# A change to a kernel

A Trainium2 kernel in raw Bass. Each change is traced through the code before it is run; then its result is given, and at the end why.

## The inputs

From the reference program:

~~~python
D_MODEL = 1024
BATCH = 1
SEQ = 256
DEPTH = 1
GDN_HEADS = 4
GDN_HEAD_DIM = 128
MLSTM_HEADS = 4
MLSTM_HEAD_DIM = 128
GDN_W = GDN_HEADS * GDN_HEAD_DIM
MLSTM_W = MLSTM_HEADS * MLSTM_HEAD_DIM
CONV_WIDTH = 4
GDN_CHUNK = 64
MLSTM_CHUNK = 64
PROJ_SIZES = (3 * GDN_W, GDN_W, GDN_HEADS, GDN_HEADS,
              2 * MLSTM_W, MLSTM_W, MLSTM_W, MLSTM_HEADS, MLSTM_HEADS)
PROJ_DIM = sum(PROJ_SIZES)
MEM_TOKENS = 256
XA_HEADS = 4
XA_HEAD_DIM = D_MODEL // XA_HEADS
PEER_HEADS = 8
PEER_N_KEYS = 128
PEER_N_EXPERTS = PEER_N_KEYS * PEER_N_KEYS
PEER_TOPK = 16
PEER_HALF = 128
PEER_QUERY_DIM = 2 * PEER_HALF
PEER_BLOCK = 128
NORM_EPS = 1e-6
DEPTH_2 = 2
N_A_LAYERS = DEPTH_2 // 2
N_B_LAYERS = DEPTH_2 - N_A_LAYERS
DN_ALPHA = (2.0 * DEPTH_2) ** 0.25
DN_BETA = (8.0 * DEPTH_2) ** -0.25
LN_EPS = 1e-5
FFN_DIM = int(math.ceil(8 * D_MODEL / 3 / 256)) * 256
SGU_HIDDEN = 4 * D_MODEL
SGU_HALF = SGU_HIDDEN // 2
SGU_GROUPS = 8
SGU_GROUP_DIM = SGU_HALF // SGU_GROUPS
def setup_inputs(seed=0):
    out = dict(first_inputs(seed))
    for name, value in second_inputs(seed + 1).items():
        if name != "x":
            out[name + "_2"] = value
    return out
def setup_inputs(seed=0):
    import zlib
    import numpy as np
    out = dict(_drawn_inputs(seed))
    spreads = {}
    factors = {'norm_mix_w': 5.847,
     'gdn_norm_w': 8.0,
     'mlstm_i_bias': 23.307,
     'mlstm_norm_w': 54.413,
     'norm_xa_w': 8.0,
     'norm_mem_w': 8.0,
     'norm_ffn_w': 64.0,
     'norm_final_w': 24.575,
     'rel_table_2': 3.962,
     'sgu_ln_g_2': 8.0,
     'sgu_ln_b_2': 51.489,
     'sgu_b_s_2': 4.709,
     'cmp_b1_2': 24.497}
    for name, (base, spread) in spreads.items():
        noise = np.random.default_rng([zlib.crc32(name.encode()), seed]).standard_normal(out[name].shape)
        drawn = base * np.exp(spread * noise) if base else spread * noise
        out[name] = jnp.asarray(drawn.astype(out[name].dtype))
    for name, factor in factors.items():
        out[name] = (out[name] * factor).astype(out[name].dtype)
    return out
~~~

## The kernel

This version passes the check below. Parts that the changes do not touch are left out, as marked.

~~~python
from contextlib import ExitStack, contextmanager
import numpy as np
import concourse.bass as bass
from concourse import mybir
F32 = mybir.dt.float32
U32 = mybir.dt.uint32
F32R = mybir.dt.float32r
ALU = mybir.AluOpType
ACT = mybir.ActivationFunctionType
AX_X = mybir.AxisListType.X
P = 128
D = 1024
SEQ = 256
TILES = SEQ // P
DC = D // P
COLS = 256
SLOT = DC * COLS
RING = 3
# ... lines 19 to 22 left out
HEADS = 4
# ... lines 24 to 28 left out
PEER_HEADS = 8
# ... lines 30 to 35 left out
SGU_GROUPS = 8
NH = 16
KVG = 4
HDIM = 64
CMP_LEN = 32
NCOLS = 116
CMP_STRIDE = 16
NCMP = SEQ // CMP_STRIDE - CMP_LEN // CMP_STRIDE + 1
SLOTS_KV = 6
# ... lines 45 to 81 left out
class Signals:
    def __init__(self, nc, ctx, size):
        self.pools = [[ctx.enter_context(nc.semaphore(f"stage_{'even' if n == 0 else 'odd'}_{m}"))
# ... lines 85 to 87 left out
    def new(self):
        self.taken += 1
        return self.pools[self.stage % 2][self.taken - 1]
# ... lines 91 to 105 left out
    def take(self, n):
        self.taken += n
        return self.taken - n
# ... lines 109 to 117 left out
    def rows(self, g):
        return self.ring[:, g % RING, :].rearrange("p (r n) -> p r n", r=2)
# ... lines 120 to 150 left out
        self.both = k.sb(ctx, name, [*shape[:-1], 2, shape[-1]], F32R)
        every = [slice(None)] * (len(shape) - 1)
        self.hi, self.lo = (self.both[(*every, q, slice(None))] for q in range(2))
    def at(self, *index):
        return self.hi[index], self.lo[index]
class Splitter:
    def __init__(self, k, ctx, g0, buffers=BUFFERS):
        self.k, self.g0, self.buffers = k, g0, buffers
        self.parts = k.split_parts
# ... lines 160 to 163 left out
        self.before = k.before
        self.high_done = k.sig.new()
        self.eaten = k.sig.new()
    def buffer(self, n):
        return (self.g0 + n) % self.buffers
    def high(self, act, n, i=0, per=0):
        if n < self.begun:
            return
        g, b = self.g0 + n, self.buffer(n)
        act.wait_ge(self.k.w.loaded[g % RING], 16 * (g // RING + per // RING * i + 1))
        if n >= self.buffers:
            act.wait_ge(self.eaten, n - self.buffers + 1 + per * i)
        elif self.before:
            act.wait_ge(*self.before.splits_eaten)
        for half in range(2):
            p = slice(half * SLOT // 2, (half + 1) * SLOT // 2)
            act.activation(self.parts[:, b, 0, p], self.k.w.slot(g)[:, p], ACT.Copy).then_inc(self.high_done, 1)
    def low(self, dve, n, i=0, per=0):
        if n < self.begun:
            return
        g, b = self.g0 + n, self.buffer(n)
        for half in range(2):
            p = slice(half * SLOT // 2, (half + 1) * SLOT // 2)
            dve.wait_ge(self.high_done, 2 * (n - self.begun) + half + 1 + 2 * per * i)
            ins = dve.tensor_tensor(self.parts[:, b, 1, p], self.k.w.slot(g)[:, p], self.parts[:, b, 0, p].bitcast(F32),
                                    ALU.subtract)
        ins.then_inc(self.k.w.used[g % RING], 1)
    def ready(self, pe, n, i=0, per=0):
        g = self.g0 + n
        pe.wait_ge(self.k.w.used[g % RING], g // RING + per // RING * i + 1)
# ... lines 194 to 197 left out
    def rows(self, n):
        return [self.parts[:, self.buffer(n), q, :].rearrange("p (r n) -> p r n", r=2) for q in range(2)]
    def finished(self, engine, n, i=0, per=0):
        engine.wait_ge(self.eaten, n + 1 + per * i)
class Beginning:
    def __init__(self, k, parts=None):
        self.k, self.g, self.parts = k, k.w.taken, parts
        self.b = self.g % BUFFERS
        k.begun, k.beginning = self.g, self
        self.high_done, self.half_done = (k.sig.new() for _ in range(2))
    def highs(self, act):
        for half in range(2):
            self.high(act, half)
    def lows(self, dve):
        for half in range(2):
            self.low(dve, half)
    def high(self, act, half):
        k, p = self.k, slice(half * SLOT // 2, (half + 1) * SLOT // 2)
        parts = k.split_parts if self.parts is None else self.parts
        act.wait_ge(k.w.loaded[self.g % RING], 16 * (self.g // RING + 1))
        act.activation(parts[:, self.b, 0, p], k.w.slot(self.g)[:, p], ACT.Copy).then_inc(self.high_done, 1)
    def low(self, dve, half):
        k, p = self.k, slice(half * SLOT // 2, (half + 1) * SLOT // 2)
        parts = k.split_parts if self.parts is None else self.parts
        dve.wait_ge(self.high_done, half + 1)
        ins = dve.tensor_tensor(parts[:, self.b, 1, p], k.w.slot(self.g)[:, p], parts[:, self.b, 0, p].bitcast(F32),
                                ALU.subtract)
        ins.then_inc(self.half_done if half == 0 else k.w.used[self.g % RING], 1)
class Before:
    def __init__(self, splits_eaten, highed=None, written=None, banks_read=(), parts=None, turn=None, ahead=0):
        self.splits_eaten, self.highed, self.written, self.banks_read = splits_eaten, highed, written, banks_read
        self.parts, self.turn, self.ahead = parts, turn, ahead
# ... lines 230 to 246 left out
def high_first(pe, before, out, operands, x_on_right, apart=False):
# ... lines 248 to 253 left out
    def high(j, chunks):
        for c in chunks:
            (lh, ll), (rh, rl) = operands(j, c)
            pe.matmul(out(j), lh, rh, start=(j if apart else 0) not in started, stop=False)
            started.add(j if apart else 0)
            if x_on_right:
                pe.matmul(out(j), ll, rh, start=False, stop=False)
            else:
                pe.matmul(out(j), lh, rl, start=False, stop=False)
# ... lines 263 to 298 left out
    return act.activation(dst, src, ACT.Copy, scale=scale)
# ... lines 300 to 303 left out
        self.nc, self.ctx, self.a = nc, ctx, a
# ... lines 305 to 308 left out
        self.before = None
        self.gains_free = None
        self.sig = Signals(nc, ctx, 68)
# ... lines 312 to 316 left out
        self.xT = Split(self, ctx, "x_transposed", [P, DC, SEQ])
# ... lines 318 to 329 left out
        self.psum = ctx.enter_context(nc.psum_tensor("banks", [P, 8, 512], F32))
    def sb(self, ctx, name, shape, dt=F32):
        self.names[name] = self.names.get(name, 0) + 1
        if self.names[name] > 1:
            name = f"{name}_{self.names[name]}"
        return ctx.enter_context(self.nc.sbuf_tensor(name, shape, dt))
    @contextmanager
    def lasting_splits(self, written=None):
# ... lines 338 to 361 left out
    def stream(self, sp):
        self.w.issue(sp, min(self.w.taken + RING, self.w.hold))
# ... lines 364 to 371 left out
def used_slot(engine, k, g, turn=None):
# ... lines 373 to 388 left out
        self.high, self.written = (k.sig.new() for _ in range(2))
# ... lines 390 to 410 left out
def turn_chunks(pe, k, src, tile, ready, first=0, normed=None, own=range(8)):
# ... lines 412 to 414 left out
        ins = pe.transpose(k.psum[:, first + 2 * tile + c // 4, c % 4 * P:(c % 4 + 1) * P], src[:, c * P:(c + 1) * P],
                           k.ident[:, :])
        if c % 4 == 3:
            ins.then_inc(ready, 1)
def stand_in(pe, k, n, bank=1):
    for _ in range(n):
        pe.matmul(k.psum[:, bank, 0:P], k.ident[:, :], k.ones[:, :], start=True, stop=True)
# ... lines 422 to 425 left out
    squared, rooted, recip, normed, banks = (k.sig.new() for _ in range(5))
    highs, lows = split_turned(k, 4, k.xT, banks, begun.high, begun.written)
    begin = Beginning(k)
# ... lines 429 to 464 left out
        self.banks, self.highed, self.written = (k.sig.new() for _ in range(3))
    def turn(self, pe, chunks):
        turn_chunks(pe, self.k, self.src, 1, self.banks, 4, None, chunks)
    def highs(self, act):
        for b in (2, 3):
            act.wait_ge(self.banks, b - 1)
            split_high(act, self.k.xT.hi[bank_part(b)], bank4(self.k, 4 + b)).then_inc(self.highed, 1)
    def lows(self, dve):
        for b in range(self.lows_from, 4):
            if b >= 2:
                dve.wait_ge(self.highed, b - 1)
            split_low(dve, self.k.xT.lo[bank_part(b)], bank4(self.k, 4 + b), self.k.xT.hi[bank_part(b)]).then_inc(self.written, 1)
# ... lines 477 to 483 left out
    def highs(act, at=0, end=4):
        for b in range(at, end):
            act.wait_ge(banks, b + 1)
            split_high(act, dst.hi[bank_part(b)], bank4(k, first + b)).then_inc(high, 1)
    def lows(dve, at=0, end=4):
        for b in range(at, end):
            dve.wait_ge(high, b + 1)
            split_low(dve, dst.lo[bank_part(b)], bank4(k, first + b), dst.hi[bank_part(b)]).then_inc(written, 1)
    return highs, lows
def split_banks(k, first, dst, banks, high, written):
    def highs(act):
        for b in range(4):
            act.wait_ge(banks, b + 1)
            split_high(act, dst.hi[:, 2 * b:2 * b + 2, :], bank2(k, first + b)).then_inc(high, 1)
    def lows(dve):
        for b in range(4):
            dve.wait_ge(high, b + 1)
            split_low(dve, dst.lo[:, 2 * b:2 * b + 2, :], bank2(k, first + b), dst.hi[:, 2 * b:2 * b + 2, :]
                      ).then_inc(written, 1)
# ... lines 503 to 506 left out
    g0 = k.w.take(len(items))
# ... lines 508 to 510 left out
        split = Splitter(k, ctx, g0)
# ... lines 512 to 611 left out
def rows_product(k, aT, slots, finish, load=None):
    g0 = k.w.take(slots)
    with ExitStack() as ctx, k.stage() as block:
        split = Splitter(k, ctx, g0)
# ... lines 616 to 646 left out
        own = slice(i * P, (i + 1) * P)
# ... lines 648 to 657 left out
        def take(dve):
            done(dve)
            for i in range(TILES):
                dve.tensor_tensor(dst[:, i, :], accumulated(k, i), dst[:, i, :], ALU.add).then_inc(added, 1)
# ... lines 662 to 667 left out
        copied = k.sig.new()
# ... lines 669 to 677 left out
KEYS_FIRST = (2, 3, 0, 1)
MIXER_PANELS = 16
def project_and_normalise(k, s, begun, bias, padded, memT):
    g0 = k.w.take(MIXER_PANELS)
    with ExitStack() as ctx, k.stage() as block:
        split = Splitter(k, ctx, g0)
# ... lines 684 to 693 left out
        weighed = root[:, :, :].rearrange("p a n -> p (a n)").rearrange("p (b c n) -> p b c n", b=4, c=4)
# ... lines 695 to 697 left out
        panel_read, narrow_landed, narrow_high, narrow_low, narrow_done, narrow_read = (k.sig.new() for _ in range(6))
        by_distance = k.sig.new()
        tapped, shaped, squared, sums, rooted, inverted, normed, scaled, gates_landed, expd, logs, cums, turned, copied, gstep = \
# ... lines 701 to 806 left out
            def take(m):
                split.finished(act, m)
                func = ACT.Silu if m in (10, 11) else ACT.Sigmoid if m >= 14 else ACT.Copy
                act.activation(destination(m), bank2(k, m % 4), func).then_inc(panel_read, 1)
# ... lines 811 to 972 left out
        diag, low, up, rowexp, A, Y, W, X = (mats(n) for n in
            ("gc_diagonal", "decay_low", "decay_up", "row_exp", "A", "AtW", "inv_T", "inv"))
        B = [mats(f"A_level_{b}") for b in range(2)]
        vb, kbg = mats("v_beta"), mats("k_beta_exp")
        col = k.sb(ctx, "gdn_columns", [P, 4, PAIRS])
        vs, ps, acts, pools, picked, multiplied, squared, Ys, updated = (k.sig.new() for _ in range(9))
        key_query, key_query_read, ahead_high, w_read = (k.sig.new() for _ in range(4))
        ahead = k.w.taken
# ... lines 981 to 1130 left out
def memory_and_recurrences(k, s, memT):
    V1 = HD + 1
    PANELS = 8
    b, bl_own = s.run[:, 1, 0, :], s.run[:, 1, 1, :]
    bl_all = s.total[:, 1, :]
    g0 = k.w.take(PANELS)
# ... lines 1137 to 1139 left out
        split = Splitter(k, ctx, g0, buffers=2)
# ... lines 1141 to 1145 left out
        S = [k.sb(ctx, f"gdn_state_{n}", [P, HEADS, HD]) for n in range(2)]
# ... lines 1147 to 1149 left out
        vs, ps, acts, pools, landed, gained, panel_done, panel_read = (k.sig.new() for _ in range(8))
        ws, outs, dstate, mouts, mdstate, vns, decayed, gds, mds, rd, mrd = (k.sig.new() for _ in range(11))
# ... lines 1152 to 1154 left out
        read, squares, gates = (s.go, s.mh), (diag, work), (s.z, s.mo)
        gl = s.glast[:, 0, :].rearrange("p (h n) -> p h n", h=HEADS)
        dec = s.glast[:, 1, :].rearrange("p (h n) -> p h n", h=HEADS)
        def spread(n):
            first = (3, 5, 3)[n]
            return k.psum[:, first:first + 2, :].rearrange("p b (a n) -> p (b a) n", n=P)
        def quad(bank, p=slice(0, P)):
            return k.psum[p, bank, :].rearrange("p (h d) -> p h d", h=HEADS)
        def two(bank, p=slice(0, P)):
# ... lines 1164 to 1272 left out
            def low(f):
                split.low(dve, f)
# ... lines 1275 to 1482 left out
        banks, high, written = (k.sig.new() for _ in range(3))
        gains_landed = k.sig.new()
        begin = Beginning(k)
# ... lines 1486 to 1515 left out
        k.before = Before((written, 4), (high, 4), (written, 4), parts=lambda m, i: TILES * (m // 2) + i + 1)
# ... lines 1517 to 1521 left out
        self.rows = k.sb(ctx, "bias_by_distance", [NH, DISTS])
class MixerState:
    def __init__(self, k, ctx):
        def sb(name, shape):
            return k.sb(ctx, name, shape)
# ... lines 1527 to 1531 left out
        self.gates = sb("gates", [P, TILES, 16])
# ... lines 1533 to 1536 left out
        self.total = sb("chunk_totals", [P, 2, HEADS * NCHUNK])
# ... lines 1538 to 1556 left out
    def mask(self, n):
        return self.consts[:, n, :]
# ... lines 1559 to 1565 left out
        scored, maxed, negated, expd, recip, scaled, turned, copied, mixed, high, written = (k.sig.new() for _ in range(11))
        highs, lows = split_banks(k, 4, k.xT, mixed, high, written)
        begin, before = Beginning(k), k.before
# ... lines 1569 to 1588 left out
            def mix(h):
                pe.wait_ge(copied, h + 1)
                for half in range(2):
                    for m in range(2):
                        lo = h * DH + half * P
                        ins = pe.matmul(k.psum[:, 4 + h, half * SEQ:(half + 1) * SEQ], v[:, m, lo:lo + P],
                                        probT[:, h, m, :], start=(m == 0), stop=(m == 1))
                ins.then_inc(mixed, 1)
# ... lines 1597 to 1640 left out
        k.before = Before((written, 4), (high, 4), (written, 4), parts=lambda m, i: m + 1)
# ... lines 1642 to 1667 left out
        def sb(name, *shape, dt=F32):
            return k.sb(ctx, name, [P, *shape], dt)
        self.qT = sb("peer_q_T", HALVES, SEQ)
# ... lines 1671 to 1684 left out
        self.gate = sb("picked_gates", TILES, PICKS)
# ... lines 1686 to 1688 left out
        self.k, self.g0 = k, g0
# ... lines 1690 to 1693 left out
        self.high_done, self.low_done, self.eaten = (k.sig.new() for _ in range(3))
        self.first = 2 * ((g0 + PEER_HEADS) % RING)
# ... lines 1696 to 1701 left out
        own = slice(half * D // 2, (half + 1) * D // 2)
# ... lines 1703 to 1712 left out
    def high(self, act, n, half):
        if half == 0:
            act.wait_ge(self.k.expert_landed[n % 6], 16 * (n // 6 + 1))
        if n >= 2:
            act.wait_ge(self.eaten, 2 * (n - 2) + half + 1)
        split_high(act, self.halves(n, half)[0], self.landing(n, half)).then_inc(self.high_done, 1)
    def low(self, dve, n, half):
        dve.wait_ge(self.high_done, 2 * n + half + 1)
        hi, lo = self.halves(n, half)
        split_low(dve, lo, self.landing(n, half), hi).then_inc(self.low_done, 1)
# ... lines 1723 to 1725 left out
GROUP = 4
# ... lines 1727 to 1734 left out
def pick_and_run_experts(k, room):
    g0 = k.w.take(PEER_HEADS)
    with ExitStack() as ctx, k.stage() as block:
        split = Splitter(k, ctx, g0)
# ... lines 1739 to 1748 left out
        begin = Beginning(k, room.next_splits)
        behind = TurnedBehind(k, room.normed_row, 2)
        gain_landed, squared, rooted, recip, normed, banks, highed = (k.sig.new() for _ in range(7))
# ... lines 1752 to 1955 left out
        def _(dve):
# ... lines 1957 to 1982 left out
            def head(h, between):
# ... lines 1984 to 2002 left out
                flat = lambda ap: ap[:, :, :, :].rearrange("p i s n -> p (i s n)")
# ... lines 2004 to 2038 left out
            for h in range(PEER_HEADS):
                most = 0 if h < FILL_FROM else 4 + per_head * (h - FILL_FROM)
                pauses = [0]
                def between():
                    slot = SLOT_LOWS.get((h, pauses[0]))
                    pauses[0] += 1
                    if slot is not None:
                        split.low(dve, slot)
                    elif h > FILL_FROM or pauses[0] > 10:
                        fill(most)
# ... lines 2049 to 2115 left out
    k.before = behind.before()
# ... lines 2117 to 2120 left out
class PostNorm:
    def __init__(self, k, ctx, split, gains, which, slots, final=False, squares=None, last=False):
# ... lines 2123 to 2144 left out
    def low(self, dve, b):
        dst = self.k.xT
        dve.wait_ge(self.highed, b + 1)
        split_low(dve, dst.lo[bank_part(b)], bank4(self.k, 4 + b), dst.hi[bank_part(b)]).then_inc(self.written, 1)
    def high(self, act, b):
        act.wait_ge(self.banks, b + 1)
        split_high(act, self.k.xT.hi[bank_part(b)], bank4(self.k, 4 + b)).then_inc(self.highed, 1)
    def vector(self, dve):
        k, gains, stat = self.k, self.gains, self.stat
# ... lines 2154 to 2156 left out
        for i in range(TILES):
            x = k.x[:, i, :]
            dve.wait_ge(self.tile_done, i + 1)
            dve.scalar_tensor_tensor(x, x, DN_ALPHA, accumulated(k, i), ALU.mult, ALU.add,
                                     accum_out=stat[:, 0, i:i + 1]).then_inc(self.summed, 1)
# ... lines 2162 to 2176 left out
    def scalar(self, act):
# ... lines 2178 to 2182 left out
        for i in range(TILES):
# ... lines 2184 to 2187 left out
            act.activation(self.sq[:, i, :], k.x[:, i, :], ACT.Square, bias=stat[:, 1, i:i + 1],
                           accum_out=stat[:, 2, i:i + 1]).then_inc(self.squared, 1)
# ... lines 2190 to 2201 left out
    def tensor(self, pe):
        if self.begin:
            turn_chunks(pe, self.k, self.k.x[:, 0, :], 0, self.banks, 4, self.normed)
            stand_in(pe, self.k, 3)
            if self.which != 0:
# ... lines 2207 to 2209 left out
                stand_in(pe, self.k, 4)
            if self.last:
                self.turn_last(pe, range(DC))
def down_tile(pe, k, aT, w, i, start, stop):
    own = slice(i * P, (i + 1) * P)
    for half in range(2):
        cols = slice(half * 512, (half + 1) * 512)
# ... lines 2217 to 2226 stand in the diff
            norm.load(sp)
            k.stream(sp)
            norm.store(sp)
        @block.tensor
        def _(pe):
            def tile(m, i):
                wh, wl = split.rows(m)
                for r in range(2):
# ... lines 2235 to 2241 stand in the diff
                split.before.part(pe, m, 1)
                tile(m, 1).then_inc(split.eaten, 1)
            for i in range(TILES):
                for m in (slots - 2, slots - 1):
                    split.ready(pe, m)
                    split.before.part(pe, m, i)
                    ins = tile(m, i)
                ins.then_inc(norm.tile_done, 1)
# ... lines 2250 to 2261 stand in the diff
        norm.ends()
class RmsNorm:
    def __init__(self, k, ctx, split, gain, gain_landed, slots, begin, rows):
        self.k, self.split, self.gain, self.gain_landed = k, split, gain, gain_landed
        self.xn = k.sb(ctx, "normed_rows", [P, TILES, D])
        self.rows = [self.xn[:, 0, :], self.xn[:, 1, :] if rows is None else rows]
# ... lines 2268 to 2274 left out
    def low(self, dve, b):
        dst = self.k.xT
        dve.wait_ge(self.highed, b + 1)
        split_low(dve, dst.lo[bank_part(b)], bank4(self.k, 4 + b), dst.hi[bank_part(b)]).then_inc(self.written, 1)
    def high(self, act, b):
        act.wait_ge(self.banks, b + 1)
        split_high(act, self.k.xT.hi[bank_part(b)], bank4(self.k, 4 + b)).then_inc(self.highed, 1)
# ... lines 2282 to 2303 left out
    def scalar(self, act):
        k, stat = self.k, self.stat
        def squares(i):
            act.wait_ge(self.added, i + 1)
            act.activation(self.rows[i], k.x[:, i, :], ACT.Square, accum_out=stat[:, 0, i:i + 1]).then_inc(self.squared, 1)
# ... lines 2309 to 2332 left out
def out_and_rms_norm(k, aT, slots, gain, gain_landed, begin, rows=None):
    g0 = k.w.take(slots)
    with ExitStack() as ctx, k.stage() as block:
# ... lines 2336 to 2341 left out
        def _(pe):
            def tile(m, i):
                wh, wl = split.rows(m)
# ... lines 2345 to 2378 left out
def swiglu(k, gains, which, final=False, compress=None):
    UNITS = FFN_DIM // COLS
# ... lines 2381 to 2384 left out
    g0 = k.w.take(3 * UNITS)
    with ExitStack() as ctx, k.stage() as block:
# ... lines 2387 to 2391 left out
        silus, gated, highs, lows = (k.sig.new() for _ in range(4))
        copied, joined = ([k.sig.new() for _ in range(2)] for _ in range(2))
# ... lines 2394 to 2396 left out
        def first(u, n):
            return n if u == 0 else 3 * u - 1 + n
        def last(u):
# ... lines 2400 to 2409 left out
        def up(pe, u, i):
            for n in range(2):
# ... lines 2412 to 2414 left out
                wh, wl = split.panel(first(u, n))
# ... lines 2416 to 2429 left out
        def down_unit(pe, u, i):
            split.ready(pe, last(u), i, PER)
            wh, wl = split.rows(last(u))
# ... lines 2433 to 2436 left out
        def last_two(pe):
            for i in range(TILES):
                for u in (UNITS - 2, UNITS - 1):
                    split.ready(pe, last(u))
                    wh, wl = split.rows(last(u))
# ... lines 2442 to 2481 left out
            def high(u, i):
                act.wait_ge(gated, u + 1 + TURN * i)
                if u >= 2:
                    split.finished(act, last(u - 2), i, PER)
                split_high(act, hidden.hi[:, u % 2, :, :], act_out[:, u % 2, :, :]).then_inc(highs, 1)
# ... lines 2487 to 2523 left out
            def low(u, i):
                dve.wait_ge(highs, u + 1 + TURN * i)
                split_low(dve, hidden.lo[:, u % 2, :, :], act_out[:, u % 2, :, :], hidden.hi[:, u % 2, :, :]).then_inc(lows, 1)
# ... lines 2527 to 2549 left out
GATED = SGU_HALF // COLS
FIRST_MIX = GATED + 4
def spatial_gating(k, gains):
# ... lines 2553 to 2555 left out
    with ExitStack() as ctx, k.stage() as block:
# ... lines 2557 to 2609 left out
            def mix(g):
                if g == 0:
                    pe.wait_ge(normed, TILES)
                    pe.wait_ge(masked, 2)
                if g >= 2:
                    pe.wait_ge(biased, g - 1)
                for half in range(2):
                    for i in range(TILES):
                        lo = g * COLS + half * P
                        at = half * SEQ + i * P
                        ins = pe.matmul(k.psum[:, 6 + g % 2, at:at + P], v[:, i, lo:lo + P], wsT[:, g, :], start=True, stop=True)
                ins.then_inc(mixed, 1)
# ... lines 2622 to 2675 left out
        def _(dve):
# ... lines 2677 to 2736 left out
            last = 2 * GATED - 1
# ... lines 2738 to 2762 left out
class CompressEnd:
# ... lines 2764 to 2769 left out
    def begin(self):
# ... lines 2771 to 2778 left out
    def gelu(self, act):
        k, n60 = self.k, KVG * NCMP
        for n in range(2):
            act.wait_ge(self.turned, n + 1)
            for c in range(2):
                act.activation(self.hid[:, n, c, :], k.psum[:, n, c * n60:(c + 1) * n60], ACT.Gelu,
                               bias=k.cols[:, COL_B1 + 2 * n + c:COL_B1 + 2 * n + c + 1]).then_inc(self.gelud, 1)
# ... lines 2786 to 2808 left out
def shared_kv(k, s, end):
    J = CMP_LEN // 2
    GN = KVG * NCMP
    g0 = k.w.take(SLOTS_KV)
    c0 = k.w.take(4)
    with ExitStack() as ctx, k.stage() as block:
# ... lines 2815 to 2819 left out
        landed, panel_read, paired, blocked, summed, copied = (k.sig.new() for _ in range(6))
# ... lines 2821 to 2823 left out
        def _(sp):
# ... lines 2825 to 2827 left out
            sp.dma_start(end.w2[:, :, :, :], k.a["cmp_w2_2"].rearrange("s (c p) d -> p s c d", p=P)).then_inc(landed, 16)
# ... lines 2829 to 2831 left out
            sp.dma_start(s.bias[:, :, :], view).then_inc(k.bias_spread, 16)
            k.stream(sp)
        @block.tensor
        def _(pe):
            for m in range(SLOTS_KV):
                split.ready(pe, m)
                wh, wl = split.panel(m)
# ... lines 2839 to 2851 left out
                ins.then_inc(split.eaten, 1)
            for n in range(2):
                pe.wait_ge(blocked, n + 1)
                for j in range(J):
# ... lines 2856 to 2860 left out
                    if j % DC == DC - 1:
                        ins.then_inc(k.w.used[(c0 + 2 * n + j // DC) % RING], 1)
        @block.scalar
        def _(act):
            for m in range(BUFFERS):
                split.high(act, m)
            for m in range(SLOTS_KV):
# ... lines 2868 to 2871 left out
                act.activation(dst[:, :, :], bank2(k, m), ACT.Copy).then_inc(panel_read, 1)
            for n in range(2):
                used_slot(act, k, c0 + 2 * n + 1)
                act.activation(end.sums[:, n, :], k.psum[0:GN, 6 + n, 0:COLS], ACT.Copy).then_inc(summed, 1)
        @block.vector
        def _(dve):
# ... lines 2878 to 2883 left out
            def positions(n):
                dve.wait_ge(paired, 2 * KVG * (n + 1))
                dve.wait_ge(landed, 32)
# ... lines 2887 to 2890 left out
            def keys(which, dst):
                dve.wait_ge(panel_read, which + 1)
                for g in range(KVG):
                    for h in range(2):
                        dve.tensor_copy(dst[half[h], g, :], raw[which][half[g % 2], g // 2, :]).then_inc(copied, 1)
# ... lines 2896 to 2907 left out
        k.idle_pool(block)
        k.before = Before((split.eaten, SLOTS_KV), banks_read=((panel_read, SLOTS_KV), (summed, 2), (copied, 16)))
def sparse_attention(k, s, gains):
# ... lines 2911 to 2924 stand in the diff
        even_read, odd_read = (k.sig.new() for _ in range(2))
        masks = k.sb(ctx, "cmp_masks", [P, 2, 16])
        gatesT = k.sb(ctx, "nsa_gates_T", [WIDTH, SEQ])
        gates_turned = k.sig.new()
        first = [k.sb(ctx, f"scores_first_{b}", [P, 2, 2, A]) for b in range(3)]
# ... lines 2930 to 2949 stand in the diff
            if m >= 2:
                queries_read(pe, m - 2)
            split.ready(pe, m)
            wh, wl = split.panel(m)
# ... lines 2954 to 2958 left out
            if halves[-1] == 1:
                ins.then_inc(split.eaten, 1)
# ... lines 2961 to 2966 left out
        def turn_gates(pe):
            pe.wait_ge(narrow_read, 1)
# ... lines 2969 to 2972 left out
        def scores(pe, pair):
            heads = (2 * pair, 2 * pair + 1)
            if pair >= 1:
                pe.wait_ge(biased, 3 * pair)
            if pair % 2 == 0:
                queries_read(pe, pair // 2)
            for i, first_bank, n in ((1, 0, B), (0, 1, A)):
                for branch, keys in enumerate((s.k_sel, s.k_win)):
                    for h in heads:
                        g, p = parts(h)
                        pe.matmul(k.psum[:, 2 * (h % 2) + first_bank, branch * n:(branch + 1) * n],
                                  qT[p, h // 2, i * P:(i + 1) * P], keys[p, g, 0:n], start=True, stop=True)
                for h in heads:
                    g, p = parts(h)
                    ins = pe.matmul(k.psum[:, 2 * (h % 2) + 1, B + 16 * i:B + 16 * i + NCMP],
                                    qT[p, h // 2, i * P:(i + 1) * P], s.k_cmp[p, g, 0:NCMP], start=True, stop=True)
            ins.then_inc(scored, 1)
        def turn(pe, h):
# ... lines 2991 to 2997 stand in the diff
                pe.transpose(k.psum[:, 4, branch * B:branch * B + A], first[b][:, hh, branch, :], k.ident[:, :])
                pe.transpose(k.psum[:, 4, branch * B + A:(branch + 1) * B], second[b][:, hh, branch, 0:A], k.ident[:, :])
                pe.transpose(k.psum[:, 5, branch * A:(branch + 1) * A], second[b][:, hh, branch, A:B], k.ident[:, :])
            for i in range(TILES):
                ins = pe.transpose(k.psum[0:NCMP, 5, B + i * A:B + (i + 1) * A], cs[b][:, hh, i, 0:NCMP], k.ident[:, :])
# ... lines 3003 to 3009 stand in the diff
                queries_read(pe, 2 + j)
            def each(out, left, right, start, stop):
                for h in heads:
                    g, p = parts(h)
# ... lines 3014 to 3025 stand in the diff
            gate_products(pe)
            for n in range(NH // 2 + 3):
                if n < NH // 2:
                    scores(pe, n)
                if n < 2:
                    queries(pe, n + 1)
                if n == 4:
                    queries(pe, 3, (1,))
# ... lines 3034 to 3079 stand in the diff
            dve.tensor_tensor(second[b][:, :, :, :], second[b][:, :, :, :], spread(c[b][:, 2, :, 1, 1:3], B), ALU.mult
                              ).then_inc(weighed, 1)
# ... lines 3082 to 3088 stand in the diff
            if q >= 3:
                dve.wait_ge(turned, 2 * q - 4)
            both = lambda bank, n: k.psum[:, bank:bank + 3:2, 0:2 * n].rearrange("p h (a n) -> p h a n", a=2)
            near = lambda lo, n: s.bias[:, h:h + 2, lo:lo + n].unsqueeze(2).broadcast_to([P, 2, 2, n])
            dve.tensor_tensor(second[b][:, :, :, :], both(0, B), near(0, B), ALU.add).then_inc(biased, 1)
            dve.tensor_tensor(first[b][:, :, :, :], both(1, A), near(P, A), ALU.add).then_inc(biased, 1)
            for i in range(TILES):
                x = P * (TILES - 1 - i) + CMP_LEN - 1
# ... lines 3097 to 3103 stand in the diff
            dve.wait_ge(biased, 3 * q + 2)
            dve.tensor_reduce(c[b][:, 0, :, 0, 1:3], first[b][:, :, :, :], AX_X, ALU.max, negate=True).then_inc(negmax, 1)
# ... lines 3106 to 3113 stand in the diff
                dve.wait_ge(high, j + 1)
                split_low(dve, k.xT.lo[:, j, :], k.psum[:, 6 + j % 2, 0:SEQ], k.xT.hi[:, j, :]).then_inc(written, 1)
            def queries_out(m):
                split.finished(dve, m)
                dve.tensor_scalar(qT[:, 2 * m:2 * m + 2, :], bank2(k, 6), HDIM ** -0.5, None, ALU.mult).then_inc(even_read, 1)
# ... lines 3119 to 3124 left out
            dve.wait_ge(landed, 16)
            dve.wait_ge(k.bias_spread, 16)
            for n in range(NH // 2 + 1):
                if n == 0:
# ... lines 3129 to 3172 stand in the diff
            def queries_out(m):
                split.finished(act, m)
                act.activation(qT[:, 2 * m:2 * m + 2, :], bank2(k, 7), ACT.Copy, scale=HDIM ** -0.5).then_inc(odd_read, 1)
# ... lines 3176 to 3180 left out
            split.high(act, 3)
            act.wait_ge(narrow_done, 1)
            act.activation(gatesT[:, :], k.psum[0:WIDTH, 5, 0:SEQ], ACT.Sigmoid).then_inc(narrow_read, 1)
# ... lines 3184 to 3206 stand in the diff
        gains = k.sb(ctx, "norm_gain_bias", [P, 2, D])
        with k.joined_stages():
            final_norm(k)
            swiglu(k, gains, 0)
            spatial_gating(k, gains)
# ... lines 3212 to 3266 left out
def mixer_and_memory(k, room):
    with ExitStack() as ctx:
        s = MixerState(k, ctx)
        with ExitStack() as core:
            bias = PositionBias(k, core)
            memT = Split(k, core, "memory_T", [P, DC, SEQ])
            with ExitStack() as inner:
                padded = k.sb(inner, "conv_input_T", [P, 20, 3 + SEQ])
                inner.enter_context(k.lasting_splits())
                rows = s.conv[:, 0:12, :].rearrange("p a n -> p (a n)")
# ... lines 3277 to 3285 left out
        with ExitStack() as inner:
            inner.enter_context(k.lasting_splits())
            gains = k.sb(inner, "norm_gains", [P, 2, D])
            qT = k.sb(inner, "xa_q_T", [P, DC, SEQ])
            with k.joined_stages():
                landed = mixer_output(k, s, k.xT, gains)
# ... lines 3292 to 3307 left out
def parameter_columns(inputs):
    rows = [inputs[n][0].reshape(-1, P) for n in ("norm_mix_w", "norm_xa_w", "norm_mem_w", "norm_ffn_w")]
# ... lines 3310 to 3335 left out
~~~

## The check

Each version is built for the chip and then run in the instruction-level simulator with its race detector on. The run must end, and the outputs must be finite and agree with the reference within bounds. A version can fail by a data race, a semaphore race, a deadlock, NaN or inf, wrong values, a read of memory that it has not written, or a refusal by the build. The simulator fills memory that was never written with NaN and refuses most reads of bytes that still belong to an earlier tile.

## Change 1, to the kernel above

~~~diff
--- before.py
+++ after.py
@@ -2217,10 +2217,11 @@
         ins = passes(pe, k.psum[:, 2 * i + half, :], (aT[0][:, own], aT[1][:, own]), (w[0][:, cols], w[1][:, cols]),
                      start, stop)
     return ins
-def out_and_norm(k, aT, slots, gains, which):
-    g0 = k.w.take(slots)
+def out_and_norm(k, aT, slots, gains, which, ahead=None):
     with ExitStack() as ctx, k.stage() as block:
-        split = Splitter(k, ctx, g0)
+        split = ahead or Splitter(k, ctx, k.w.take(slots))
+        split_ahead, used_ahead = (2, 1) if ahead else (0, 0)
+        split.before = k.before
         norm = PostNorm(k, ctx, split, gains, which, slots)
         @block.sync
         def _(sp):
@@ -2235,7 +2236,7 @@
                     ins = down_tile(pe, k, aT.at(slice(0, P), 2 * m + r), (wh[:, r, :], wl[:, r, :]), i,
                                     m == 0 and r == 0, m == slots - 1 and r == 1)
                 return ins
-            for m in range(slots - 2):
+            for m in range(used_ahead, slots - 2):
                 split.ready(pe, m)
                 split.before.part(pe, m, 0)
                 tile(m, 0)
@@ -2250,12 +2251,12 @@
             norm.tensor(pe)
         @block.scalar
         def _(act):
-            for m in range(slots):
+            for m in range(split_ahead, slots):
                 split.high(act, m)
             norm.scalar(act)
         @block.vector
         def _(dve):
-            for m in range(slots):
+            for m in range(split_ahead, slots):
                 split.low(dve, m)
             norm.vector(dve)
         k.idle_pool(block)
@@ -2911,14 +2912,16 @@
     with ExitStack() as ctx:
         qT = k.sb(ctx, "nsa_q_T", [P, DC, SEQ])
         gates = k.sb(ctx, "nsa_gates", [P, TILES, 3 * NH])
-        query_and_attend(k, s, qT, gates)
-    out_and_norm(k, k.xT, 4, gains, 4)
+        rows = query_and_attend(k, s, qT, gates)
+    out_and_norm(k, k.xT, 4, gains, 4, rows)
 def query_and_attend(k, s, qT, gates):
     A, B = SEQ // 2, SEQ
     QUERIES, WIDTH = 4, 3 * NH
     g0 = k.w.take(QUERIES)
     with ExitStack() as ctx, k.stage() as block:
         split = Splitter(k, ctx, g0)
+        rows = Splitter(k, ctx, k.w.take(4))
+        rows.before = None
         narrow = k.sb(ctx, "narrow_panel", [P, DC, WIDTH])
         narrows = Split(k, ctx, "narrow_split", [P, DC, WIDTH])
         narrow_landed, narrow_high, narrow_low, narrow_done, narrow_read = (k.sig.new() for _ in range(5))
@@ -2930,20 +2933,19 @@
         second = [k.sb(ctx, f"scores_second_{b}", [P, 2, 2, B]) for b in range(3)]
         cs = [k.sb(ctx, f"cmp_scores_{b}", [P, 2, TILES, 16]) for b in range(3)]
         turned_sets = 4
-        pT = [k.sb(ctx, f"probabilities_T_{b}", [P, 2, 2, A]) for b in range(turned_sets)]
-        pT_last = [k.sb(ctx, f"probabilities_last_T_{b}", [P, 2, A]) for b in range(turned_sets)]
-        cT = [k.sb(ctx, f"cmp_probabilities_T_{b}", [16, SEQ]) for b in range(turned_sets)]
+        turned_T = [k.sb(ctx, f"probabilities_T_{b}", [P, 8, A]) for b in range(turned_sets)]
+        pT, pT_last, cT = ([t[:, n:m, :] for t in turned_T] for n, m in ((0, 4), (4, 6), (6, 8)))
         c = [k.sb(ctx, f"softmax_columns_{b}", [P, 3, 2, TILES, 3]) for b in range(3)]
-        landed, scored, biased, negmax, expd, vs, weighed, turned, copied, outs, high, written = \
-            (k.sig.new() for _ in range(12))
-        begin = Beginning(k)
+        landed, scored, biased, negmax, shifted, expd, vs, weighed, turned, copied, outs, high, written = \
+            (k.sig.new() for _ in range(13))
+        gates_masked = k.sig.new()
         def parts(h):
             return h // 4, slice((h % 2) * HDIM, (h % 2 + 1) * HDIM)
         @block.sync
         def _(sp):
             lo = C_MISC * P + 16
             sp.dma_start(masks[:, :, :], k.a["constants"][:, lo:lo + 32].rearrange("p (i n) -> p i n", i=2)).then_inc(landed, 16)
-            k.stream(sp)
+            k.w.issue(sp, rows.g0 + RING)
         def queries_read(engine, m):
             engine.wait_ge((even_read, odd_read)[m % 2], m // 2 + 1)
         def queries(pe, m, halves=range(2)):
@@ -2991,7 +2993,7 @@
             b, hh = h // 2 % 3, h % 2
             pe.wait_ge(weighed, h // 2 + 1)
             if h >= 1:
-                pe.wait_ge(copied, 3 * h)
+                pe.wait_ge(copied, h)
             else:
                 pe.wait_ge(narrow_read, 2)
             for branch in range(2):
@@ -3003,7 +3005,7 @@
             ins.then_inc(turned, 1)
         def mix(pe, j):
             heads = (2 * j, 2 * j + 1)
-            pe.wait_ge(copied, 3 * heads[1] + 3)
+            pe.wait_ge(copied, heads[1] + 1)
             if j >= 2:
                 pe.wait_ge(written, j - 1)
             else:
@@ -3014,12 +3016,22 @@
                     ins = pe.matmul(k.psum[p, 6 + j % 2, out], left(slice(g * HDIM, (g + 1) * HDIM), g), right(h % turned_sets),
                                     start=start, stop=stop)
                 return ins
-            each(slice(0, SEQ), lambda d, g: s.v_cmp[0:NCMP, g, :], lambda b: cT[b][0:NCMP, :], True, False)
+            each(slice(0, SEQ), lambda d, g: s.v_cmp[0:NCMP, g, :], lambda b: cT[b][0:NCMP, :, :].rearrange("p i t -> p (i t)"), True, False)
             for branch, v in enumerate((s.v_sel, s.v_win)):
-                each(slice(0, SEQ), lambda d, g: v[:, 0, d], lambda b: pT[b][:, branch, :, :].rearrange("p i t -> p (i t)"),
+                each(slice(0, SEQ), lambda d, g: v[:, 0, d], lambda b: pT[b][:, 2 * branch:2 * branch + 2, :].rearrange("p i t -> p (i t)"),
                      False, False)
                 ins = each(slice(A, B), lambda d, g: v[:, 1, d], lambda b: pT_last[b][:, branch, :], False, branch == 1)
             ins.then_inc(outs, 1)
+        def output_product(pe, i):
+            if i == 0:
+                pe.wait_ge(biased, 3 * NH // 2)
+                pe.wait_ge(written, 2)
+                rows.ready(pe, 0)
+            wh, wl = rows.rows(0)
+            for r in range(2):
+                ins = down_tile(pe, k, k.xT.at(slice(0, P), r), (wh[:, r, :], wl[:, r, :]), i, r == 0, False)
+            if i == 1:
+                ins.then_inc(rows.eaten, 1)
         @block.tensor
         def _(pe):
             queries(pe, 0)
@@ -3034,46 +3046,46 @@
                 if n == 0:
                     turn_gates(pe)
                 if n == NH // 2:
-                    pe.wait_ge(biased, 3 * NH // 2)
-                    stand_in(pe, k, 6)
-                if n == NH // 2 + 1:
-                    stand_in(pe, k, 4)
-                    pe.wait_ge(expd, NH // 2)
-                    stand_in(pe, k, 12)
+                    output_product(pe, 0)
                 if 2 <= n < NH // 2 + 2:
                     turn(pe, 2 * (n - 2))
-                if n >= NH // 2 + 1:
-                    stand_in(pe, k, 5)
-                if n >= 3:
+                if 3 <= n < NH // 2 + 2:
                     mix(pe, n - 3)
                 if 2 <= n < NH // 2 + 2:
                     turn(pe, 2 * (n - 2) + 1)
+                if n == NH // 2 + 1:
+                    output_product(pe, 1)
+                if n == NH // 2 + 2:
+                    mix(pe, n - 3)
                 if n == 2:
                     queries(pe, 3, (0,))
         def spread(ap, n):
             return ap.unsqueeze(3).broadcast_to([P, 2, 2, n])
-        def mask(dve, q):
+        def mask_gates(dve):
+            own = gates[:, :, :].rearrange("p i (h n) -> p i h n", n=3)[:, 0, :, 0]
+            dve.wait_ge(narrow_read, 2)
+            dve.tensor_tensor(own, own, masks[:, 0, 0:1].broadcast_to([P, NH]), ALU.mult).then_inc(gates_masked, 1)
+        def shift(dve, q):
             own = cs[q % 3][:, :, :, 0:NCMP]
-            dve.wait_ge(expd, q + 1)
-            dve.tensor_tensor(own, own, masks[:, :, 0:NCMP].unsqueeze(1).broadcast_to([P, 2, TILES, NCMP]), ALU.mult).then_inc(vs, 1)
+            dve.wait_ge(negmax, 3 * q + 3)
+            dve.tensor_tensor(own, own, spread(c[q % 3][:, 0, :, :, 0], NCMP), ALU.add).then_inc(shifted, 1)
         def total(dve, q):
             b = q % 3
-            dve.wait_ge(vs, 5 * q + 1)
+            dve.wait_ge(expd, q + 1)
             dve.tensor_reduce(c[b][:, 1, :, :, 0], cs[b][:, :, :, 0:NCMP], AX_X, ALU.add).then_inc(vs, 1)
-        def guard(dve, q):
-            dve.wait_ge(vs, 5 * q + 2)
-            dve.tensor_scalar(flat(q, 1), flat(q, 1), 1e-30, None, ALU.max).then_inc(vs, 1)
         def inverse(dve, q):
-            dve.wait_ge(vs, 5 * q + 3)
+            dve.wait_ge(vs, 3 * q + 1)
             dve.reciprocal(flat(q, 2), flat(q, 1)).then_inc(vs, 1)
         def gate(dve, q):
-            dve.wait_ge(vs, 5 * q + 4)
+            dve.wait_ge(vs, 3 * q + 2)
+            if q == 0:
+                dve.wait_ge(gates_masked, 1)
             weight = c[q % 3][:, 2, :, :, :]
             dve.tensor_tensor(weight, weight, gates[:, :, 6 * q:6 * q + 6].rearrange("p i (h n) -> p h i n", h=2), ALU.mult
                               ).then_inc(vs, 1)
         def weigh(dve, q):
             b = q % 3
-            dve.wait_ge(vs, 5 * q + 5)
+            dve.wait_ge(vs, 3 * q + 3)
             own = cs[b][:, :, :, 0:NCMP]
             dve.tensor_tensor(own, own, spread(c[b][:, 2, :, :, 0], NCMP), ALU.mult)
             dve.tensor_tensor(first[b][:, :, :, :], first[b][:, :, :, :], spread(c[b][:, 2, :, 0, 1:3], A), ALU.mult)
@@ -3082,7 +3094,7 @@
         def flat(q, kind):
             return c[q % 3][:, kind, :, :, :].rearrange("p h i n -> p (h i n)")
         def pair(dve, q, last):
-            steps = [mask, total, guard, inverse, gate, weigh] if last is not None else []
+            steps = [total, inverse, gate, weigh] if last is not None else []
             between = lambda: steps and steps.pop(0)(dve, last)
             b, h = q % 3, 2 * q
             dve.wait_ge(scored, q + 1)
@@ -3097,7 +3109,6 @@
                 ins = dve.tensor_tensor(cs[b][:, :, i, 0:NCMP], k.psum[:, 1:4:2, B + 16 * i:B + 16 * i + NCMP],
                                         s.bias[:, h:h + 2, x:x + CMP_STRIDE * (NCMP - 1) + 1:CMP_STRIDE], ALU.add)
             ins.then_inc(biased, 1)
-            between()
             dve.wait_ge(biased, 3 * q + 1)
             dve.tensor_reduce(c[b][:, 0, :, 1, 1:3], second[b][:, :, :, :], AX_X, ALU.max, negate=True).then_inc(negmax, 1)
             between()
@@ -3106,8 +3117,9 @@
             between()
             dve.wait_ge(biased, 3 * q + 3)
             dve.tensor_reduce(c[b][:, 0, :, :, 0], cs[b][:, :, :, 0:NCMP], AX_X, ALU.max, negate=True).then_inc(negmax, 1)
-            for _ in range(3):
-                between()
+            between()
+            shift(dve, q)
+            between()
         @block.vector
         def _(dve):
             def output(j):
@@ -3129,44 +3141,41 @@
                     pair(dve, n, None)
                 elif n < NH // 2:
                     if n == 1:
-                        dve.wait_ge(narrow_read, 2)
+                        mask_gates(dve)
                     pair(dve, n, n - 1)
                     if n == 1:
                         queries_out(2)
+                    if n == 2:
+                        rows.low(dve, 0)
                 else:
-                    for step in (mask, total, guard, inverse, gate, weigh):
+                    for step in (total, inverse, gate, weigh):
                         step(dve, n - 1)
-                    begin.lows(dve)
                 if n >= 4:
                     output(n - 4)
+            rows.low(dve, 1)
             for j in range(NH // 2 - 3, NH // 2):
                 output(j)
         @block.scalar
         def _(act):
-            def exps(q):
-                b = q % 3
-                for i, scored_of, done in ((1, second, 1), (0, first, 2)):
-                    act.wait_ge(negmax, 3 * q + done)
-                    for hh in range(2):
-                        for branch in range(2):
-                            act.activation(scored_of[b][:, hh, branch, :], scored_of[b][:, hh, branch, :], ACT.Exp,
-                                           bias=c[b][:, 0, hh, i, branch + 1:branch + 2],
-                                           accum_out=c[b][:, 1, hh, i, branch + 1:branch + 2])
-                act.wait_ge(negmax, 3 * q + 3)
+            def exps(q, i):
+                b, scored_of = q % 3, (first, second)[i]
+                act.wait_ge(negmax, 3 * q + 2 - i)
                 for hh in range(2):
-                    for i in range(TILES):
-                        ins = act.activation(cs[b][:, hh, i, 0:NCMP], cs[b][:, hh, i, 0:NCMP], ACT.Exp,
-                                             bias=c[b][:, 0, hh, i, 0:1])
-                ins.then_inc(expd, 1)
+                    for branch in range(2):
+                        act.activation(scored_of[b][:, hh, branch, :], scored_of[b][:, hh, branch, :], ACT.Exp,
+                                       bias=c[b][:, 0, hh, i, branch + 1:branch + 2],
+                                       accum_out=c[b][:, 1, hh, i, branch + 1:branch + 2])
+            def cmp_exps(q):
+                own = cs[q % 3][:, :, :, 0:NCMP]
+                act.wait_ge(shifted, q + 1)
+                act.activation(own, own, ACT.Exp).then_inc(expd, 1)
             def copy(h):
                 act.wait_ge(turned, h + 1)
                 b = h % turned_sets
                 if h >= turned_sets:
                     act.wait_ge(outs, (h - turned_sets) // 2 + 1)
-                flat = lambda ap: ap.rearrange("p a n -> p (a n)")
-                act.activation(pT[b][:, :, :, :].rearrange("p a i n -> p (a i n)"), k.psum[:, 4, :], ACT.Copy).then_inc(copied, 1)
-                act.activation(flat(pT_last[b][:, :, :]), k.psum[:, 5, 0:B], ACT.Copy).then_inc(copied, 1)
-                act.activation(cT[b][0:NCMP, :], k.psum[0:NCMP, 5, B:2 * B], ACT.Copy).then_inc(copied, 1)
+                act.activation(turned_T[b][:, :, :].rearrange("p a n -> p (a n)"),
+                               k.psum[:, 4:6, :].rearrange("p b n -> p (b n)"), ACT.Copy).then_inc(copied, 1)
             def output(j):
                 act.wait_ge(outs, j + 1)
                 split_high(act, k.xT.hi[:, j, :], k.psum[:, 6 + j % 2, 0:SEQ]).then_inc(high, 1)
@@ -3184,23 +3193,29 @@
             for n in range(NH // 2 + 3):
                 if 2 <= n < NH // 2 + 2:
                     copy(2 * (n - 2))
+                if n < NH // 2:
+                    exps(n, 1)
+                if 2 <= n < NH // 2 + 2:
                     copy(2 * (n - 2) + 1)
                 if n < NH // 2:
-                    exps(n)
+                    exps(n, 0)
+                    cmp_exps(n)
                 if n == 0:
                     queries_out(1)
                     act.wait_ge(gates_turned, 1)
                     act.activation(gates[:, :, :], k.psum[:, 5, SEQ:SEQ + TILES * WIDTH].rearrange("p (i n) -> p i n", i=TILES),
                                    ACT.Copy).then_inc(narrow_read, 1)
+                    split.finished(act, 1)
+                    rows.high(act, 0)
                 if n == 3:
                     queries_out(3)
                 if n == NH // 2:
-                    begin.highs(act)
+                    rows.high(act, 1)
                 if n >= 3:
                     output(n - 3)
         k.idle_pool(block)
-        k.before = Before((written, NH // 2), (high, NH // 2), (written, NH // 2), ((copied, 3 * NH),),
-                          parts=lambda m, i: 2 * m + 2)
+        k.before = Before((split.eaten, QUERIES), (high, NH // 2), (written, NH // 2), parts=lambda m, i: 2 * m + 2)
+        return rows
 def second_block(k):
     with ExitStack() as ctx:
         ctx.enter_context(k.lasting_splits(k.next_splits))
~~~

### Trace

1. Hunks in order.
   - `out_and_norm` takes an optional ready-made `Splitter`, sets `split.before = k.before`, skips panel 0 on PE and highs/lows 0 and 1.
   - `sparse_attention` hands over `rows`, a second splitter on four more ring slots.
   - `pT`, `pT_last`, `cT` become views of `turned_T`; `shifted` and `gates_masked` are new; `Beginning` goes.
   - `k.stream` becomes `k.w.issue(sp, rows.g0 + RING)`.
   - `copied` counts one per head, not three.
   - `output_product` runs panel 0 into banks 0-3; stand-ins go.
   - `mask` and `guard` go; `mask_gates` and `shift` come; `vs` counts three per pair.
   - `exps` is split by tile, `cmp_exps` is one activation, `copy` is one activation over banks 4-5.
   - `k.before` changes, losing `banks_read`.

2. Layout of `turned_T`. The turn writes bank 4 at `branch * B` and `branch * B + A`, so blocks 0-3 are 2*branch+i. Bank 5 columns 0-255 are blocks 4, 5 (last, per branch), and 256-511 are blocks 6, 7 (compressed, per tile). Views (0,4), (4,6), (6,8) and `pT[b][:, 2 * branch:2 * branch + 2, :]` agree. Bytes per buffer: 8*128*4 = 4096, equal to the old 2048+1024+1024, so space does not grow here.

3. Does the wide copy read unwritten PSUM? `cT` transposes write only `[0:NCMP, 5, B...]`, while the copy reads 128 partitions. Bank 5 belongs to the one persistent `banks` tensor. Earlier norm stages transpose eight chunks into banks 4-7 through `turn_chunks(pe, ..., 4, ...)`, with 128 partitions and all 512 columns, so those bytes are written and finite. The mix reads only `cT[b][0:NCMP, ...]`. The Trainium skill's advanced-details page says one instruction may read several PSUM banks. This closes.

4. Copy counts. `turn(h)` waits `copied >= h`, one increment for each head before it. `mix(j)` waits `heads[1] + 1`: 2 for j=0, 8 for j=3, 16 for j=7. Buffer reuse: `copy(4)` waits `outs >= 1`, which is `mix(0)` reading buffers 0 and 1. These agree with one increment.

5. Softmax counts. Pair q produces `negmax` 3q+1 (second), 3q+2 (first), 3q+3 (compressed). `exps(q, 1)` waits 3q+1 and uses `second`; `exps(q, 0)` waits 3q+2 and uses `first`. `shift` waits 3q+3, `cmp_exps` waits `shifted >= q + 1`, and `total` waits `expd >= q + 1`. `total`, `inverse`, `gate` yield `vs` 3q+1..3q+3, and `weigh` waits 3q+3. For q=7 that is 22, 23, 24. Four `between()` calls remain for four steps. ScalarE's queue is strict FIFO by the skill's PSUM page, so `expd` on the last Exp follows the accumulated sums.

6. Does `cs` get overwritten early? Pair 3 reuses buffer 0 after `turned >= 2`, both heads of pair 0; pair 7 reuses buffer 1 after `turned >= 10`, heads through 9, including pair 4. The `c` columns are freed by the earlier `expd` and vector steps.

7. Values without mask and guard. Tile 1 window keys use bias column j, so a column stands for distance t-j. Compressed scores use x = 31+16n in the same table, which is the distance to the block's end. Future window keys get no other mask in the printed softmax, so the table must suppress negative distances, and future blocks get the same suppression. After subtraction of the row maximum, one term is exp(0)=1, so the sum is at least 1 and `guard` is not needed. Rows with no block are t<31, all in tile 0; `mask_gates` multiplies component 0 of tile 0 by `masks[:, 0, 0:1]`, block 0's validity. `gate(0)` waits `gates_masked`. `masks` is covered by `landed >= 16`, gates by `narrow_read >= 2`. Values hold.

8. Split buffers for `rows`. The value of `BUFFERS` is in an omitted line; the explicit `buffers=2` elsewhere and the lone `split.high(act, 3)` fit 3. Row panel 0 then uses query 1's buffer; `split.finished(act, 1)` waits two eaten panels. Row 1 uses query 2's; ScalarE has passed `queries_out(3)`, eaten 4, at n=3, before `rows.high(act, 1)` at n=8. DVE lows follow `high_done`, so their overwrite is ordered too. Row 2, in the next stage, waits `(split.eaten, 4)`. Row 3 waits rows `eaten >= 1`, which product 1 supplies.

9. Ring. Queries are g..g+3, rows g+4..g+7. Issuing to `rows.g0 + RING` loads through g+6, just what `taken + RING` gave earlier at taken=g+4. `rows.ready(0)` needs `used`, given by `rows.low(0)` at DVE n=2. The next stage's `k.stream` loads g+7.

10. Can `output_product` collide with scores? It writes banks 0,1 for tile 0 and 2,3 for tile 1. PE first waits `biased >= 24`, so every DVE read of banks 0-3 is done, and no later score is issued. Later turns use 4,5 and mixes 6,7. `written >= 2` gives xT chunks 0 and 1, high and low, the operands for r=0,1. `r == 0` starts each bank; the next stage begins at m=1 with start false. The first stand-ins in the next stage stand in `norm.tensor`, after the products. The sums survive.

11. Deadlock, by trips. At trip n, PE runs scores(n), turn(2n-4), mix(n-3), turn(2n-3). Trip 4: ScalarE copy(4) needs turn(4), exps(4,1) needs DVE pair(4), which needs scores(4) and turned 4, both already issued; copy(5) then needs turn(5), which needs copy(4). `queries_out(3)` on ScalarE at n=3 needs PE `queries(3,(1,))` at n=4, reached after scores(4) on pair 3's biases; pair 3 needs expd 3, from ScalarE n=2. PE n=8: biased 24 comes from DVE n=7, which needs expd 7 from ScalarE n=6 and output(3), whose mix ran at PE n=6. DVE `rows.low(1)` needs ScalarE n=8, which needs copy(13), hence turn(13) and weighed 7, all earlier. Mix(7) needs written 6, output(5) after `rows.low(1)`. No cycle.

12. Next stage's banks without `banks_read`. PE has passed `copied >= 16` in mix(7), covering banks 4 and 5, and biased 24 for banks 0-3. Parts give `written` 4, 6, 8 for m=1, 2, 3, covering banks 6 and 7. Eaten ends at 1+1=2, the earlier total for `range(slots - 2)`.

13. `rows.high_done` and `rows.eaten` come from the query stage's pool and rise again one stage later. Lows 2 and 3 expect counts 5-8, after four increments. `Before` already carries waits into the following stage, so a clear before that stage's waits would break that protocol; the exact clearing lines are left out. The omitted `begun` rule is likewise not shown.

14. The riskiest access is the early accumulation into banks 0-3, closed by `pe.wait_ge(biased, 3 * NH // 2)`. What remains uncertain is the omitted semaphore clearing across the stage boundary. No fault follows from the printed lines, so the forecast is a pass.

Verdict before the run: it passes the check (chance of passing: 82 in 100).

### Result

The version passed the check. It also gave the right result on a Trainium2 chip.

## Why change 1 passed

A near version failed with a data race:

~~~text
PsumBankConflict: PSUM bank conflict (core 0): Activation READ(banks) and the earlier PE WRITE(banks) both use PSUM bank 5, partitions 0-31, and nothing orders them: the earlier instruction is PE instruction #12207 and engine Activation is only synchronized with PE instructions through #12203.
Prior Instruction I-21680 :  PE Matmult out=[dt.float32@banks_set+2560:[[4096, 128], [1, 128]]] in=[dt.float32@ones_set:[[128, 128], [1, 128]], dt.float32@ident_set:[[128, 128], [1, 128]]] start_tensor_calc=True stop_tensor_calc=True tile_size=(128, 128) tile_position=(0, 0) 
[cut]
~~~

From that version to this one:

~~~diff
--- before.py
+++ after.py
@@ -3054,6 +3054,4 @@
                 if 2 <= n < NH // 2 + 2:
                     turn(pe, 2 * (n - 2) + 1)
-                if n == NH // 2:
-                    stand_in(pe, k, 4, 5 + n % 2)
                 if n == NH // 2 + 1:
                     output_product(pe, 1)
~~~

The riskiest interval runs from a turn to its copy. `turn` fills banks 4 and 5, and `copy(h)` now reads both at once through `k.psum[:, 4:6, :]`. That read starts after `act.wait_ge(turned, h + 1)`, which orders it only behind the PE work up to the turn's last transpose. PE must therefore not touch bank 5 again until the copy is done.

In this version the next PE writer of bank 5 is the next turn, held by `pe.wait_ge(copied, h)`. In between, `scores` and, once `biased` has reached 24, `output_product` write banks 0 to 3, `mix` writes 6 and 7, and the two halves of `queries(pe, 3, ...)` write 7.

The near version had `stand_in(pe, k, 4, 5 + n % 2)` at n = 8, hence bank 5, directly after `turn(pe, 13)`. No wait on `copied` stood between the two. The message shows that write: offset 2560 is 5 × 512, 128 columns, operands `ident` and `ones`. Activation was ordered only through #12203 and the write is #12207, likely the last of the four stand-ins. The reader is likely `copy(13)`.

The rule comes from the message and the Trainium skill's PSUM page: two engines on one bank and quadrant need an order. The near version was not run on a chip.

The trace in hindsight. Steps 4 and 10 decide it: `copied` counts one per head, and the products, turns and mixes use separate banks. No step tested the interval between a turn and its copy as a place where another PE write could land.

Step 11 is false in "which needs expd 7 from ScalarE n=6 and output(3)". All three `biased` increments of pair 7 precede its first `between()` and `output(3)`. The 24th needs, from earlier DVE work, `expd` 6 and `output(2)`; the absence of a cycle stands. The same slip weakens "pair 3 needs expd 3": that holds for the whole pair, but the biases that `scores(4)` waits for come before its first `between()` and need only `expd` 2.

Step 7 is incomplete: "x = 31+16n" holds for tile 1, while tile 0 uses 159+16n.

Steps 7, 8 and 13 rested on the unseen table, `BUFFERS`, `begun` and the clearing of semaphores. The pass settles those doubts for this run's outcome.

To carry over. When filler matmuls are placed or removed beside a PSUM transpose, check that no PE write to that bank follows the signalled transpose before a wait on the reader's completion.
